# A change to a kernel

A Trainium2 kernel in raw Bass. Each change is traced through the code before it is run; then its result is given, and at the end why.

## The inputs

From the reference program:

~~~python
D_MODEL = 1024
BATCH = 1
SEQ = 1024
DEPTH = 1
PLE_DIM = 256
MLA_HEADS = 4
QK_NOPE_DIM = 128
QK_ROPE_DIM = 64
QK_HEAD_DIM = QK_NOPE_DIM + QK_ROPE_DIM
V_HEAD_DIM = 128
Q_LORA_RANK = 256
KV_LORA_RANK = 128
ROPE_THETA = 10000.0
MLA_WIDTH = MLA_HEADS * V_HEAD_DIM
Q_BLOCK = 128
MLSTM_HEADS = 4
MLSTM_HEAD_DIM = 128
MLSTM_WIDTH = MLSTM_HEADS * MLSTM_HEAD_DIM
CONV_WIDTH = 4
CHUNK = 64
D_MIX = MLA_WIDTH + MLSTM_WIDTH
IN_SIZES = (Q_LORA_RANK, KV_LORA_RANK, QK_ROPE_DIM, MLSTM_WIDTH, MLSTM_WIDTH, MLSTM_WIDTH, MLSTM_WIDTH, MLSTM_HEADS, MLSTM_HEADS)
D_IN = sum(IN_SIZES)
D_FF = ((8 * D_MODEL + 3 * 256 - 1) // (3 * 256)) * 256
EPS = 1e-6
N_MIXERS = 2
POOL_EXPAND = 2
D_POOL = POOL_EXPAND * D_MODEL
POOL_WINDOWS = (2, 4, 8, 16)
N_POOL_GROUPS = len(POOL_WINDOWS)
POOL_GROUP = D_POOL // N_POOL_GROUPS
HEAD_DIM = 64
N_HEADS = D_MODEL // HEAD_DIM
N_KV = 4
HPG = N_HEADS // N_KV
D_ATT = N_HEADS * HEAD_DIM
D_KV = N_KV * HEAD_DIM
N_BRANCH = 3
def setup_inputs(seed=0):
    out = dict(first_inputs(seed))
    for name, value in second_inputs(seed + 1).items():
        if name != "x":
            out[name + "_2"] = value
    return out
def setup_inputs(seed=0):
    import zlib
    import numpy as np
    out = dict(_drawn_inputs(seed))
    spreads = {}
    factors = {'q_norm': 5.979,
     'kv_norm': 3.629,
     'conv_b': 18.407,
     'gate_bias_i': 200.0,
     'ln_g_2': 21.896,
     'ln_b_2': 22.506,
     'pool_scale_2': 73.297,
     'mlstm_norm': 7.061}
    for name, (base, spread) in spreads.items():
        noise = np.random.default_rng([zlib.crc32(name.encode()), seed]).standard_normal(out[name].shape)
        drawn = base * np.exp(spread * noise) if base else spread * noise
        out[name] = __import__('jax').numpy.asarray(drawn.astype(out[name].dtype))
    for name, factor in factors.items():
        out[name] = (out[name] * factor).astype(out[name].dtype)
    return out
~~~

## The kernel

This version passes the check below. Parts that the changes do not touch are left out, as marked.

~~~python
from contextlib import ExitStack
import concourse.bass as bass
from concourse import mybir
F32 = mybir.dt.float32
F32R = mybir.dt.float32r
I32 = mybir.dt.int32
ACT = mybir.ActivationFunctionType
ALU = mybir.AluOpType
AX = mybir.AxisListType
P = 128
S = 1024
D = 1024
HALF = 512
# ... lines 14 to 22 left out
QLORA, KVLORA = 256, 128
# ... lines 24 to 29 left out
DP = 2048
GROUPS = 4
GW = DP // GROUPS
WINDOWS = (2, 4, 8, 16)
HALO = 16
# ... lines 35 to 46 left out
class Chain:
    def __init__(self, sem):
        self.sem, self.at = sem, 0
    def mark(self, instruction):
        instruction.then_inc(self.sem, 1)
        self.at = self.at + 1
    def wait(self, engine):
        engine.wait_ge(self.sem, self.at)
    def do(self, engine, instruction):
        self.mark(instruction)
        self.wait(engine)
def build(nc, a, out):
    ctx = ExitStack()
    with ctx:
        def sem(name):
            return ctx.enter_context(nc.semaphore(name))
        Z = 200 * KB + 8000
# ... lines 64 to 66 left out
        def at(name, shape, offset, dt=F32):
            return nc.alloc_sbuf_tensor_at(name, shape, dt, offset=base + offset)
        A, B, C, E, M = 56 * KB, 120 * KB, 152 * KB, 184 * KB, 200 * KB
        SLOT = [0, 16 * KB, 32 * KB, C, C + 16 * KB]
        S2 = SLOT[2]
        w_hi = [at(f"w_hi{s}", [P, 2048], SLOT[s], F32R) for s in range(5)]
        w_lo = [at(f"w_lo{s}", [P, 2048], SLOT[s] + 8 * KB, F32R) for s in range(5)]
# ... lines 74 to 93 left out
        pool_gain = col(16)
        inv_count = col(HALO)
# ... lines 96 to 207 left out
        x_sum = [(at(f"xs_hi{i}", [P, 4, HALF], A + 16 * KB * i, F32R),
                  at(f"xs_lo{i}", [P, 4, HALF], A + 16 * KB * i + 8 * KB, F32R)) for i in range(4)]
        xs_raw = [at(f"xs_raw{i}", [P, 4, HALF], A + 16 * KB * i + 8 * KB) for i in range(4)]
        x_row = [at(f"x_row{i}", [P, D], o) for i, o in enumerate(
            (SPARE, Z + 8320, SLOT[1], SLOT[1] + 4 * KB, SLOT[1] + 8 * KB, SLOT[1] + 12 * KB))]
        w_sum_first = at("w_sum_first", [P, 4, HALF], Z)
        x_copy = at("x_copy", [P, 4, HALF], Z)
        W1 = HALO + S
# ... lines 216 to 222 stand in the diff
        m_lo = at("m_lo", [P, 4, S], A, F32R)
        m_hi = at("m_hi", [P, 4, S], A + 16 * KB, F32R)
        g_hi = at("g_hi", [P, 4, S], C, F32R)
        g_lo = at("g_lo", [P, 4, S], C + 16 * KB, F32R)
        gt = at("gt", [P, 2, HALF], Z)
# ... lines 228 to 230 left out
        ln_dev = at("ln_dev", [P, 2, D], Z + 4 * KB)
        ps = ctx.enter_context(nc.psum_tensor("ps", [P, 8, HALF], F32))
# ... lines 233 to 235 left out
        x3_dram = nc.dram_tensor("x3_rows", [S, D], F32, kind="Internal").ap()
        m_dram = nc.dram_tensor("m_rows", [8, P, 2 * S], F32, kind="Internal").ap()
# ... lines 238 to 252 left out
        sq_ready, gates_abs, gates_log, gates_rows, gates_spilled = map(sem, (
            "sq_ready", "gates_abs", "gates_log", "gates_rows", "gates_spilled"))
        kpe_prod, kpe_shift, kpe_sum = map(sem, ("kpe_prod", "kpe_shift", "kpe_sum"))
        rot_ang, rot_sin = sem("rot_ang"), sem("rot_sin")
        conv_done, latent_ready = map(sem, ("conv_done", "latent_ready"))
        head_w, head_g, heads_in = sem("head_w"), sem("head_g"), sem("heads_in")
        act_head, dve_head = sem("act_head"), sem("dve_head")
        up_full, up_taken, qp_ready, mqkv_ready = map(sem, (
            "up_full", "up_taken", "qp_ready", "mqkv_ready"))
        s_full, nm_ready, probs_done, p_ready = map(sem, (
            "s_full", "nm_ready", "probs_done", "p_ready"))
        pt_full, pt_taken, o_full, o_taken = map(sem, ("pt_full", "pt_taken", "o_full", "o_taken"))
        st_full, mk_full, e_ready, dt_ready, ib_ready, st_ready, mk_nat, kw_ready, qin_ready = map(sem, (
            "st_full", "mk_full", "e_ready", "dt_ready", "ib_ready", "st_ready", "mk_nat", "kw_ready", "qin_ready"))
        num_full, num_taken, cn_full, cn_done = map(sem, (
            "num_full", "num_taken", "cn_full", "cn_done"))
        kpe_split, latent_split, heads_split, up_split = map(sem, (
            "kpe_split", "latent_split", "heads_split", "up_split"))
        hsq_ready, hvar_ready, hs_ready, ht_full = map(sem, ("hsq_ready", "hvar_ready", "hs_ready", "ht_full"))
        msplit_ready, mix_full, mix_taken, mix_used = map(sem, (
            "msplit_ready", "mix_full", "mix_taken", "mix_used"))
        gains_in, xblk_in, h1_ready, h1_spilled = map(sem, (
            "gains_in", "xblk_in", "h1_ready", "h1_spilled"))
        sd1_ready, sd2_ready = sem("sd1_ready"), sem("sd2_ready")
        down_full, silu_ready, hid_ready, hid_hi_ready, hid_split, y_added = map(sem, (
            "down_full", "silu_ready", "hid_ready", "hid_hi_ready", "hid_split", "y_added"))
        raw_in = [sem("raw_in0"), sem("raw_in1")]
        w_summed, w_split, std_full, prod_full, prod_copied, quad_summed = map(sem, (
            "w_summed", "w_split", "std_full", "prod_full", "prod_copied", "quad_summed"))
        fs_raw, fs_hi_ready, fs_split = map(sem, ("fs_raw", "fs_hi_ready", "fs_split"))
        hid_stored = sem("hid_stored")
        hid_back = [sem("hid_back0"), sem("hid_back1")]
        p_in, pt2_full, p_hi_ready, p_split, pp_full, pp_taken = map(sem, (
            "p_in", "ple_t_full", "p_hi_ready", "p_split", "pp_full", "pp_taken"))
        h2_normed = sem("h2_normed")
        pg_full, sig_ready, x3_ready, x3_hi_ready, x3_split = map(sem, (
# ... lines 289 to 298 stand in the diff
            "ln_mean", "ln_shift", "ln_normed", "ln_gained", "out_ready", "pool_rows_ready", "out_stored"))
        dve_own = Chain(sem("dve_own"))
        act_own = Chain(sem("act_own"))
        T_OUT, T_PLE, T_PG, T_POOL = 10, 14, 15, 19
# ... lines 303 to 306 left out
        pw_in, pw_grp, pw_out = a["pool_w_in_2"][0], a["pool_w_grp_2"][0], a["pool_w_out_2"][0]
# ... lines 308 to 311 left out
        def wcols(s, k, m):
            c = k * 256 + m * P
            return w_hi[s][:, c:c + P], w_lo[s][:, c:c + P]
        N_QUADS = 2 * FG - 2
        POOL_QUADS = 16
        LAST_Q = N_QUADS + POOL_QUADS - 1
        ORDER = (0, 1, 2, 3, 4, 5, 6)
        bank_of = (0, 1, 2, 3, 0, 2, 3)
        FIRST_ORDER = (0, 4, 1, 2, 3, 5, 6)
        def quad_full(q, o):
# ... lines 322 to 332 stand in the diff
            return raw_w[r][:, k, :].rearrange("p (k n) -> p k n", k=4)[:, :, c * P:(c + 1) * P]
        def raw_landed(t):
# ... lines 335 to 340 left out
        def sp_program(sp):
            def load(t, sources):
                for h in range(2):
                    sp.wait_ge(parted[h], t)
                    src, view = sources(h)
                    sp.dma_start(view, src).then_inc(staged[h], 16)
            def cols_tile(w, c0):
                return lambda h: (half_cols(w, h, c0), stage[:, h, :].rearrange("p (k n) -> p k n", k=4))
            def rows_tile(w, r0):
                return lambda h: (half_rows(w, h, r0), stage[:, h, :])
            def x_rows(t):
                sp.dma_start(x_nat[:, t, :], a["x"][0, t * P:(t + 1) * P, :]).then_inc(rows_in[t], 16)
            def column(dst, src):
                sp.dma_start(dst, src, **SMALL).then_inc(cols_in, 16)
            src, view = zip(*(cols_tile(w_in, 0)(h) for h in range(2)))
            for t in range(2):
                x_rows(t)
            for h in range(2):
                sp.dma_start(view[h], src[h]).then_inc(staged[h], 16)
# ... lines 360 to 416 left out
            def load_raw(r, sources):
                for h in range(2):
                    src, view = sources(h)
                    sp.dma_start(view, src).then_inc(raw_in[r], 16)
# ... lines 421 to 459 left out
            sp.wait_ge(prod_full, 7 * N_QUADS - 6)
            hid_load(0, 0)
            sp.wait_ge(prod_full, 7 * N_QUADS - 2)
# ... lines 463 to 471 left out
            sp.wait_ge(prod_full, 7 * N_QUADS)
# ... lines 473 to 475 left out
            sp.wait_ge(quad_summed, 4 * N_QUADS)
# ... lines 477 to 482 left out
            sp.wait_ge(w_split, 7 * N_QUADS + 8 + 4 * FG - 4)
            load(T_PLE, rows_tile(w_pp, 0))
# ... lines 485 to 495 stand in the diff
            load(T_PG, cols_tile(w_pg, 0))
            for j in range(1, 4):
                load(T_PG + j, cols_tile(w_pg, 256 * j))
            for h in range(2):
                sp.wait_ge(parted[h], T_POOL)
            load_raw(0, raw_cols(0, pw_in, pool_col(0)))
            def x3_store(t, done):
                sp.wait_ge(xr_ready, t + 1)
# ... lines 504 to 510 left out
            for i in range(8):
                for q in (2 * i + 2, 2 * i + 3):
                    if q < POOL_QUADS:
                        sp.wait_ge(w_split, blocks_split(N_QUADS + q - 2) + 7)
                        load_raw(q % 2, raw_cols(q % 2, pw_in, pool_col(q)))
# ... lines 516 to 547 stand in the diff
                earlier = sum(e < t for e in POOL_BIAS)
                if t in POOL_BIAS:
                    sp.wait_ge(pool_rows_ready, earlier + 1)
# ... lines 551 to 554 left out
        def half(n):
            return slice(n * HALF, (n + 1) * HALF)
        def pool_program(pool):
# ... lines 558 to 566 left out
            own.mark(g.affine_select(out=causal[:], in_=causal[:], compare_op=ALU.is_ge, fill=NEG,
# ... lines 568 to 657 left out
            def split_block(slot, src):
# ... lines 659 to 661 left out
                g.tensor_tensor(view(lo), src, view(hi).bitcast(F32), ALU.subtract).then_inc(w_split, 1)
# ... lines 663 to 692 left out
            product_blocks(3, 1, lambda o: pool.wait_ge(prod_full, o + 1))
            start = pool_hi.at
            with pool.Fori(2, FG, 1) as i:
                pool_hi.at = start + 14 * (i - 2)
                for r in range(2):
                    product_blocks(2 * i + r, r, lambda o: pool.wait_ge(prod_full, 7 * (2 * i + r - 3) + o + 1))
# ... lines 699 to 704 left out
            pool.wait_ge(prod_full, 7 * N_QUADS - 3)
            down_blocks(0, 0)
            pool.wait_ge(prod_full, 7 * N_QUADS)
# ... lines 708 to 730 left out
            pool.wait_ge(pg_full, 12)
            pool.wait_ge(w_summed, 4 * N_QUADS + 4)
# ... lines 733 to 742 stand in the diff
                    if o in SUM_AT:
                        pool.wait_ge(w_summed, 4 * (N_QUADS + q) + SUM_AT[o])
                    pool.wait_ge(prod_full, quad_full(N_QUADS + q - 1, o))
                    src = (wblock(3 - q % 2, o // 6, 0 if o == 0 else 1) if o in (0, 4, 6)
                           else w_sum[q % 2][:, SUM_OF[o], :])
                    split_block(o, src)
            for q in range(1, POOL_QUADS):
                pool_blocks(q)
            for i in range(GROUPS):
                if i:
                    pool.wait_ge(out_tile_used, i)
                part(T_POOL + 3 * i, (1 + 3 * i) % 2, landed(T_POOL + 3 * i))
                if i:
                    pool.wait_ge(out_full, 16 * i)
                else:
                    pool.wait_ge(prod_full, quad_full(LAST_Q, 3))
                part(T_POOL + 3 * i + 1, (2 + 3 * i) % 2, landed(T_POOL + 3 * i + 1))
                pool.wait_ge(grp_full, 8 * i + 8)
                part(T_POOL + 3 * i + 2, (3 + 3 * i) % 2, landed(T_POOL + 3 * i + 2))
# ... lines 762 to 768 left out
        def pe_program(pe):
            mm, tr = nc.tensor.matmul, nc.tensor.transpose
# ... lines 771 to 1027 left out
            def quad(q, bank0, factors, order=ORDER, sums=None):
                for i, o in enumerate(order):
# ... lines 1030 to 1038 left out
                    three(ps[:, bank0 + bank_of[o], :], terms, start=(o < 4), onto=(o >= 4)).then_inc(prod_full, 1)
# ... lines 1040 to 1052 left out
            with pe.Fori(2, FG, 1) as g:
                pe.wait_ge(silu_ready, 4 * g)
                pe.wait_ge(quad_summed, 8 * g - 12)
                quad(2 * g - 2, 0, factors)
                pe.wait_ge(hid_ready, 4 * g)
                pe.wait_ge(quad_summed, 8 * g - 8)
# ... lines 1059 to 1104 left out
            for j in range(16):
# ... lines 1106 to 1108 left out
                ts = slice(n * HALF, (n + 1) * HALF)
                terms = [(w_hi[1][:, k * 1024 + m * P:k * 1024 + (m + 1) * P],
                          w_lo[1][:, k * 1024 + m * P:k * 1024 + (m + 1) * P],
                          p_hi[:, k, ts], p_lo[:, k, ts]) for k in range(2)]
                three(ps[:, j % 4, :], terms).then_inc(pp_full, 1)
# ... lines 1114 to 1120 stand in the diff
            pe.wait_ge(rows_split, 32 + 2 * TB)
            for i in range(4):
                tile_ready(T_PG + i)
                for j in range(4):
# ... lines 1125 to 1127 left out
                    if i >= 2:
                        pe.wait_ge(sig_ready, 4 * (i - 2) + j + 1)
                    proj_t(b, i % 2, j % 2, j // 2, h2_hi, h2_lo).then_inc(pg_full, 1)
                    if i == 3 and j == 2:
                        pe.wait_ge(sig_ready, 12)
# ... lines 1133 to 1163 stand in the diff
            for i in range(1, 8):
                q = N_QUADS + 2 * i
                pe.wait_ge(c11_ready, i)
                pe.wait_ge(quad_summed, 4 * q - 4)
                quad(q, 0, x_factors)
                pe.wait_ge(zs_ready, 4 * i)
                pe.wait_ge(quad_summed, 4 * q)
                quad(q + 1, 4, x_factors)
            for g in range(GROUPS):
# ... lines 1173 to 1188 stand in the diff
                        terms = [(w_hi[s][:, k * 512 + m * P:k * 512 + (m + 1) * P],
                                  w_lo[s][:, k * 512 + m * P:k * 512 + (m + 1) * P],
                                  m_hi[:, k, ts], m_lo[:, k, ts]) for k in range(4)]
                        three(ps[:, b, :], terms).then_inc(grp_full, 1)
                for hf in range(2):
                    for r in range(2):
                        tile_ready(T_POOL + 3 * g + 1 + r)
# ... lines 1196 to 1198 left out
                        for j in range(8 * hf, 8 * hf + 8):
                            t, n = j // 2, j % 2
                            if r == 0 and hf == 0:
                                pe.wait_ge(gt_ready, n8 + j + 1)
                            elif r == 0:
                                pe.wait_ge(y2_added, n16 + j - 7)
                            terms = []
                            for k in range(2):
                                ts, c = slice(t * P, (t + 1) * P), k * 1024 + n * HALF
                                terms.append((g_hi[:, 2 * r + k, ts], g_lo[:, 2 * r + k, ts],
                                              w_hi[s][:, c:c + HALF], w_lo[s][:, c:c + HALF]))
# ... lines 1210 to 1214 left out
        def act_program(act):
# ... lines 1216 to 1225 left out
            for q in range(TB // 2):
                x_norm(2 * q)
                x_norm(2 * q + 1)
                for t in (2 * q, 2 * q + 1):
                    for j in range(2):
                        act.wait_ge(rows_full, 2 * t + j + 1)
                        f(u_hi[:, 4 * j:4 * j + 4, t * P:(t + 1) * P],
                          ps[:, 4 + 2 * (t % 2) + j, :].rearrange("p (k n) -> p k n", k=4),
                          ACT.Copy).then_inc(rows_hi, 1)
# ... lines 1235 to 1239 left out
            for n in range(2):
                for m in range(2):
                    act.wait_ge(in_full, 2 * n + m + 1)
                    f(c_q[:, m, half(n)], ps[:, 2 * n + m, :], ACT.Copy).then_inc(in_taken, 1)
            for n in range(2):
                act.wait_ge(in_full, 5 + n)
                f(c_kv[:, half(n)], ps[:, 4 + n, :], ACT.Copy).then_inc(in_taken, 1)
            for n in range(2):
# ... lines 1248 to 1253 left out
                f(f_row[:, half(n)], ps[96:96 + HEADS, b, :], ACT.Copy).then_inc(in_taken, 1)
# ... lines 1255 to 1258 left out
            f(k_tmp[0:64, :], k_pe[64:P, :], ACT.Copy).then_inc(kpe_shift, 1)
            def raw_rows(c):
                for n in range(2):
# ... lines 1262 to 1265 left out
                    f(raw[:, c % 2, CONV - 1 + n * HALF:CONV - 1 + (n + 1) * HALF], ps[:, q % 8, :],
                      ACT.Copy).then_inc(in_taken, 1)
# ... lines 1268 to 1277 left out
            f(k_pe[64:P, :], k_pe[0:64, :], ACT.Copy).then_inc(act_head, 1)
# ... lines 1279 to 1283 left out
            for j in range(4):
                act.wait_ge(in_full, 24 + j + 1)
                width = QLORA if j < 2 else KVLORA
                sd = sd_q if j < 2 else sd_kv
                f(sd[:, half(j % 2)], ps[:, j, :], ACT.Sqrt, bias=EPS, scale=1.0 / width).then_inc(in_taken, 1)
            act.wait_ge(gates_spilled, 64)
            for q in range(28, 36):
                act.wait_ge(in_full, q + 1)
                t, c = 2 * (q % 4), 2 * P * ((q - 28) // 4)
                f(m_v[:, t:t + 2, c:c + 2 * P], ps[:, q % 8, :].rearrange("p (t n) -> p t n", t=2),
                  ACT.Copy).then_inc(in_taken, 1)
# ... lines 1295 to 1302 left out
            def head_copies(h, first=False):
# ... lines 1304 to 1306 left out
                f(mq_h[:], m_qk[:, bass.ds(h, 1), :], ACT.Copy).then_inc(mqkv_ready, 1)
                f(mk_h[:], m_qk[:, bass.ds(h + 4, 1), :], ACT.Copy, scale=MH_SCALE).then_inc(mqkv_ready, 1)
            def copy_values(h, first=False):
                if not first:
                    act.wait_ge(cn_full, 8 * h)
                f(vo[:, :, 0:P], m_v[:, :, bass.ds(h * P, P)], ACT.Copy).then_inc(mqkv_ready, 1)
            def take_queries(h):
                for j in (0, 1):
                    act.wait_ge(up_full, 8 * h + j + 1)
                    f(q_n_hi[:, half(j)], ps[:, j, :], ACT.Copy, scale=QK_SCALE).then_inc(up_taken, 1)
# ... lines 1317 to 1400 left out
            def take_f(t):
                for j in range(2):
                    act.wait_ge(rows_full, 16 + 2 * t + j + 1)
                    f(f_part[j][t // 4][0][:, :, (t % 4) * P:(t % 4 + 1) * P],
                      ps[:, 4 + 2 * (t % 2) + j, :].rearrange("p (k n) -> p k n", k=4),
                      ACT.Copy).then_inc(rows_hi, 1)
# ... lines 1407 to 1423 left out
            for k in range(4):
                act.wait_ge(fs_raw, 3 * k + 3)
                for i in (1, 0, 2):
                    f(f_sum[i][0][:, k, :], f_raw[i][:, k, :], ACT.Copy).then_inc(fs_hi_ready, 1)
# ... lines 1428 to 1431 left out
            f(f_sum[3][0][:], f_raw[3][:], ACT.Copy).then_inc(fs_hi_ready, 1)
            def copy_products(q, bank0, copies):
                for j, o in enumerate((0, 2, 3)):
                    act.wait_ge(prod_full, quad_full(q, o))
                    f(copies[:, j, :], ps[:, bank0 + bank_of[o], :], ACT.Copy).then_inc(prod_copied, 1)
            def silu_quad(q, bank0, dst, done):
                act.wait_ge(quad_summed, 4 * q + 2)
                f(dst[:, 3, :], dst[:, 3, :], ACT.Silu).then_inc(done, 1)
                act.wait_ge(prod_full, quad_full(q, 4))
                f(dst[:, 0, :], ps[:, bank0, :], ACT.Silu).then_inc(done, 1)
                for j, b in enumerate((2, 1)):
                    act.wait_ge(quad_summed, 4 * q + 3 + j)
                    f(dst[:, b, :], dst[:, b, :], ACT.Silu).then_inc(done, 1)
            def gate_quad(q, g, first=False):
                if first:
                    act.wait_ge(fs_split, 4)
                else:
                    act.wait_ge(quad_summed, 4 * q - 2)
# ... lines 1450 to 1452 left out
            def up_quad(q):
                act.wait_ge(quad_summed, 4 * q - 2)
# ... lines 1455 to 1460 left out
            def hid_part(j, r):
                for b in range(4):
                    f(hid_hi[r][:, b % 2, half(b // 2)], hid_in[r][:, b, :], ACT.Copy).then_inc(hid_hi_ready, 1)
            act.wait_ge(hid_back[0], 16)
            hid_part(0, 0)
            act.wait_ge(prod_full, 7 * N_QUADS - 2)
# ... lines 1467 to 1480 left out
            def h2_part(t):
                for j in range(2):
                    act.wait_ge(rows_full, 32 + 2 * t + j + 1)
                    f(h2_hi[:, 4 * j:4 * j + 4, t * P:(t + 1) * P],
                      ps[:, 4 + 2 * (t % 2) + j, :].rearrange("p (k n) -> p k n", k=4),
                      ACT.Copy).then_inc(rows_hi, 1)
            for t in range(TB - 1):
                h2_norm(t)
            for j in range(4):
                act.wait_ge(pt2_full, j + 1)
                f(p_hi[:, j // 2, half(j % 2)], ps[:, j, :], ACT.Copy).then_inc(p_hi_ready, 1)
# ... lines 1492 to 1495 left out
            for j in range(16):
                act.wait_ge(pp_full, j + 1)
                f(pp[:, j // 2, half(j % 2)], ps[:, j % 4, :], ACT.Copy).then_inc(pp_taken, 1)
# ... lines 1499 to 1501 left out
            def x3_part(j):
                act.wait_ge(x3_ready, j + 1)
                m, n = 2 * (j // 4) + j % 2, (j // 2) % 2
                f(x_part[m // 4, n][0][:, m % 4, :], x_raw[:, m, half(n)], ACT.Copy).then_inc(x3_hi_ready, 1)
            def take_row(t):
# ... lines 1507 to 1546 stand in the diff
                    later_copies(q, 0)
                    act.wait_ge(xr_last, 32)
                else:
                    act.wait_ge(quad_summed, 4 * q - 2)
                    copy_products(q, 0, x_copy)
                    act.wait_ge(m_stored[0], 16 * i)
                act.wait_ge(prod_full, quad_full(q, 4))
                f(u_row[0][:, HALO:HALO + HALF], ps[:, 0, :], ACT.Copy).then_inc(c11_ready, 1)
                act.wait_ge(quad_summed, 4 * q + 2)
# ... lines 1556 to 1574 stand in the diff
            for t in range(TB):
                act.wait_ge(ln_mean, t + 1)
# ... lines 1577 to 1583 left out
        def dve_program(dve):
            v = nc.vector
            own = dve_own
            def half(n):
                return slice(n * HALF, (n + 1) * HALF)
# ... lines 1589 to 1859 left out
            def quad_sums(q, bank0, copies, dst, sums=None, times=None):
                dve.wait_ge(prod_full, quad_full(q, 1))
                dve.wait_ge(prod_copied, 3 * q + 1)
                v.tensor_tensor(copies[:, 3, :], copies[:, 0, :], ps[:, bank0 + 1, :], ALU.add).then_inc(quad_summed, 1)
                dve.wait_ge(prod_copied, 3 * q + 3)
                own.do(dve, v.tensor_tensor(copies[:, 1, :], copies[:, 1, :], copies[:, 2, :], ALU.add))
                dve.wait_ge(quad_summed, 4 * q + 1)
                v.tensor_tensor(dst[3], copies[:, 3, :], copies[:, 1, :], ALU.add).then_inc(quad_summed, 1)
                if times:
                    dve.wait_ge(quad_summed, 4 * q + 2)
# ... lines 1870 to 1872 left out
                if times:
                    dve.wait_ge(prod_full, quad_full(q, 4))
                    v.tensor_tensor(dst[0], ps[:, bank0, :], silu_g[:, 0, :], ALU.mult).then_inc(hid_ready, 1)
                for j, b in enumerate((2, 1)):
                    dve.wait_ge(prod_full, quad_full(q, 5 + j))
                    v.tensor_tensor(dst[b], copies[:, 3, :], ps[:, bank0 + 2 + j, :], ALU.add).then_inc(quad_summed, 1)
                    if times:
                        dve.wait_ge(quad_summed, 4 * q + 3 + j)
# ... lines 1881 to 1941 left out
            def x3_low(j):
                i, m, n = X3_SPLIT.index(j), 2 * (j // 4) + j % 2, (j // 2) % 2
                dve.wait_ge(x3_hi_ready, i + 1)
                x_h, x_l = x_part[m // 4, n]
                v.tensor_tensor(x_l[:, m % 4, :], x_raw[:, m, half(n)], x_h[:, m % 4, :].bitcast(F32),
                                ALU.subtract).then_inc(x3_split, 1)
            for j in range(16):
# ... lines 1949 to 1953 left out
                dve.wait_ge(sig_ready, j + 1)
                own.do(dve, v.tensor_tensor(x_raw[o], sig[:, j % 2, :], x_raw[o], ALU.mult))
                own.do(dve, v.tensor_tensor(x_raw[o], x_raw[o], h2_lo[o].bitcast(F32), ALU.add))
                v.tensor_tensor(x_raw[o], x_raw[o], h2_hi[o].bitcast(F32), ALU.add).then_inc(x3_ready, 1)
# ... lines 1958 to 1960 left out
            dve.wait_ge(x3_ready, 16)
            def x_sums(i, k):
                if i == 0:
                    ins = v.tensor_tensor(xs_raw[0][:, k, :], x_raw[:, k, half(1)], x_raw[:, k, half(0)], ALU.subtract)
                elif i == 1:
                    ins = v.tensor_tensor(xs_raw[1][:, k, :], x_raw[:, 4 + k, half(1)], xs_raw[0][:, k, :], ALU.subtract)
                elif i == 2:
                    ins = v.tensor_tensor(xs_raw[2][:, k, :], x_raw[:, 4 + k, half(1)], x_raw[:, k, half(1)], ALU.subtract)
                else:
                    ins = v.tensor_tensor(xs_raw[3][:, k, :], x_raw[:, 4 + k, half(0)], xs_raw[1][:, k, :], ALU.subtract)
                ins.then_inc(xs_ready, 1)
            for j in range(3):
                if j:
# ... lines 1974 to 1985 stand in the diff
                block_sums(N_QUADS + q, w_sum[q % 2], 3 - q % 2)
            dve.wait_ge(xr_full, TB)
            pool_sums(1)
            dve.wait_ge(xr_last, 32)
# ... lines 1990 to 2006 stand in the diff
                if i:
                    for c in range(2):
                        dve.wait_ge(m_stored[c], 16 * i)
                quad_sums(q, 0, x_copy, rows, None if i == 7 else lambda: pool_sums(2 * i + 2))
                dve.wait_ge(c11_ready, i + 1)
                dve.wait_ge(quad_summed, 4 * q + 4)
                window_rows(i, 0)
                window_rows(i, 1)
# ... lines 2015 to 2021 stand in the diff
                                       neg_inv_d, ALU.add, ALU.mult).then_inc(ln_mean, 1)
            def row_shift(t):
# ... lines 2024 to 2031 left out
            def gain_deviations(t):
                dve.wait_ge(ln_mean, t + 1)
                own.mark(v.scalar_tensor_tensor(ln_dev[:, t % 2, :], y2[:, t, :], neg_mean[:, t:t + 1], ln_gain[:],
                                                ALU.add, ALU.mult))
            def scale_deviations(t):
                dve.wait_ge(row_sd, 16 + t + 1)
# ... lines 2038 to 2049 stand in the diff
                for j in range(8):
                    m, n = j % 4, j // 4
# ... lines 2052 to 2058 stand in the diff
                                    ALU.subtract).then_inc(g_split, 1)
                for j in range(16):
                    q, t = 16 * g + j, j // 2
                    dve.wait_ge(out_full, q + 1)
                    rows = y2[:, t, half(j % 2)]
                    if g == 0:
                        dve.wait_ge(y2_in, 64)
                    else:
                        dve.wait_ge(y2_added, q - 15)
                    if g < GROUPS - 1:
                        v.tensor_tensor(rows, ps[:, j % 8, :], rows, ALU.add).then_inc(y2_added, 1)
                        if j in (3, 6, 9, 12):
                            pool_rows_lo(g + 1, (j - 3) // 3)
# ... lines 2072 to 2126 left out
~~~

## The check

Each version is built for the chip and then run in the instruction-level simulator with its race detector on. The run must end, and the outputs must be finite and agree with the reference within bounds. A version can fail by a data race, a semaphore race, a deadlock, NaN or inf, wrong values, a read of memory that it has not written, or a refusal by the build. The simulator fills memory that was never written with NaN and refuses most reads of bytes that still belong to an earlier tile.

## Change 1, to the kernel above

~~~diff
--- before.py
+++ after.py
@@ -216,7 +216,6 @@
         u_row = [at("u_row0", [P, W1], Z + 8320), at("u_row1", [P, W1], C + 8 * KB + 8 * W1)]
         z_buf = at("z_buf", [P, 4, HALF], C)
         win = at("win", [P, 2, W1], C + 8 * KB)
-        fix = at("fix", [P, HALO], Z + 8320 + 4 * W1)
         y2 = at("y2", [P, TB, D], A + 32 * KB)
         m_in = at("m_in", [P, 4, S], B)
         z_in = at("z_in", [P, 2, 4, HALF], B + 16 * KB)
@@ -289,10 +288,11 @@
             "pg_full", "sig_ready", "x3_ready", "x3_hi_ready", "x3_split"))
         out_full, y2_added, out_tile_used = map(sem, ("out_full", "y2_added", "out_tile_used"))
         xr_full, xr_ready, xr_stored, xr_last = map(sem, ("xr_full", "xr_ready", "xr_stored", "xr_last"))
-        xs_ready, xs_hi_ready, xs_split, xs_pool = map(sem, ("xs_ready", "xs_hi_ready", "xs_split", "xs_pool"))
+        xs_ready, xs_hi_ready, xs_split = map(sem, ("xs_ready", "xs_hi_ready", "xs_split"))
         c11_ready, pm_ready, zs_ready, z_stored = map(sem, ("c11_ready", "pm_ready", "zs_ready", "z_stored"))
         m_stored = [sem("m_stored0"), sem("m_stored1")]
-        m_back, z_back, y2_in = map(sem, ("m_back", "z_back", "y2_in"))
+        m_back = [sem("m_back0"), sem("m_back1")]
+        z_back, y2_in = sem("z_back"), sem("y2_in")
         pm_hi_ready, pm_split = sem("pm_hi_ready"), sem("pm_split")
         grp_full, gt_ready, g_hi_ready, g_split = map(sem, ("grp_full", "gt_ready", "g_hi_ready", "g_split"))
         ln_mean, ln_shift, ln_normed, ln_gained, out_ready, pool_rows_ready, out_stored = map(sem, (
@@ -322,11 +322,13 @@
             return 7 * q + (FIRST_ORDER.index(o) if isinstance(q, int) and q == N_QUADS else o) + 1
         def blocks_split(q):
             return 8 + 7 * q + (4 * FG if isinstance(q, int) and q >= N_QUADS else 0)
+        PHASE = (1, 3, 2, 0)
         def pool_col(q):
-            return 256 * (q // 2) + DP * (q % 2)
+            return GW * PHASE[q // 4] + 256 * (q // 2 % 2) + DP * (q % 2)
         def pool_landed(q):
             return 32 * ((17, 16)[q % 2] + q // 2 + 1)
         SUM_ORDER = (0, 1, 3, 2)
+        ROW_BANK = (0, 2, 4, 6, 4, 6, 2, 4)
         X3_SPLIT = [j for j in range(16) if not (j < 8 and j % 4 >= 2)]
         def wblock(t, c, k):
             r = 0 if t < 2 else (t - 1) % 2
@@ -485,11 +487,11 @@
             def grp_load(g):
                 grp = pw_grp.rearrange("g c d -> (g c) d")
                 load(T_POOL + 3 * g, lambda h: (
-                    grp[GW * g + 256 * h:GW * g + 256 * h + 256, :].rearrange("(k p) n -> p k n", p=P),
+                    grp[GW * PHASE[g] + 256 * h:GW * PHASE[g] + 256 * h + 256, :].rearrange("(k p) n -> p k n", p=P),
                     stage[:, h, :].rearrange("p (k n) -> p k n", k=2)))
             def m_load(g):
                 for e in range(2):
-                    sp.dma_start(m_in[:, 2 * e:2 * e + 2, :].rearrange("p c n -> p (c n)"), m_dram[2 * g + e]).then_inc(m_back, 16)
+                    sp.dma_start(m_in[:, 2 * e:2 * e + 2, :].rearrange("p c n -> p (c n)"), m_dram[2 * g + e]).then_inc(m_back[e], 16)
             def z_load(g):
                 for e in range(2):
                     sp.dma_start(z_in[:, e, :, :].rearrange("p b n -> p (b n)"), z_dram[2 * g + e]).then_inc(z_back, 16)
@@ -516,32 +518,39 @@
                 if i == 7:
                     sp.wait_ge(w_split, blocks_split(LAST_Q) + 7)
                     grp_load(0)
+                    for c in range(2):
+                        sp.wait_ge(m_stored[c], 16 * 2)
+                    sp.wait_ge(prod_full, quad_full(LAST_Q, 0))
+                    m_load(0)
                 for c in range(2):
                     sp.wait_ge(pm_ready, 2 * i + c + 1)
                     sp.dma_start(m_dram[i][:, c * S:(c + 1) * S], u_row[c][:, HALO:W1]).then_inc(m_stored[c], 16)
                 if i == 7:
-                    for c in range(2):
-                        sp.wait_ge(m_stored[c], 16 * 8)
-                    sp.wait_ge(prod_full, quad_full(LAST_Q, 0))
-                    m_load(0)
+                    sp.wait_ge(z_stored, 16 * 2)
+                    sp.wait_ge(prod_full, quad_full(LAST_Q, 4))
+                    z_load(0)
                 sp.wait_ge(zs_ready, 4 * i + 4)
                 sp.dma_start(z_dram[i], z_buf[:].rearrange("p b n -> p (b n)")).then_inc(z_stored, 16)
-            sp.wait_ge(z_stored, 16 * 8)
+            def out_load(g, r):
+                load(T_POOL + 3 * g + 1 + r, rows_tile(pw_out, GW * PHASE[g] + 256 * r))
             sp.wait_ge(prod_full, quad_full(LAST_Q, 6))
-            z_load(0)
+            out_load(0, 0)
             sp.wait_ge(xr_last, 32)
             for b in range(4):
                 rows = x3_dram[2 * b * P:2 * (b + 1) * P, :].rearrange("(t p) n -> p t n", p=P)
                 sp.dma_start(y2[:, 2 * b:2 * b + 2, :], rows).then_inc(y2_in, 16)
-            for g in range(GROUPS):
-                if g:
-                    grp_load(g)
-                    sp.wait_ge(pm_split, 4 * g)
-                    m_load(g)
-                    sp.wait_ge(gt_ready, 8 * g)
-                    z_load(g)
-                load(T_POOL + 3 * g + 1, rows_tile(pw_out, GW * g))
-                load(T_POOL + 3 * g + 2, rows_tile(pw_out, GW * g + 256))
+            out_load(0, 1)
+            for c in range(2):
+                sp.wait_ge(m_stored[c], 16 * 8)
+            sp.wait_ge(z_stored, 16 * 8)
+            for g in range(1, GROUPS):
+                grp_load(g)
+                sp.wait_ge(pm_split, 4 * g)
+                m_load(g)
+                sp.wait_ge(gt_ready, 8 * g)
+                z_load(g)
+                out_load(g, 0)
+                out_load(g, 1)
             sp.dma_start(ln_gain[:], a["ln_g_2"][0].partition_broadcast(P)).then_inc(gains_in, 16)
             sp.dma_start(ln_bias[:], a["ln_b_2"][0].partition_broadcast(P)).then_inc(gains_in, 16)
             for t in STORE_ORDER:
@@ -733,10 +742,7 @@
             for o in FIRST_ORDER:
                 src = wblock(3, o // 6, 0 if o == 0 else 1) if o in (0, 4, 6) else w_sum_first[:, SUM_OF[o], :]
                 split_block(o, src)
-            for j in (2, 3):
-                i = SUM_ORDER[j]
-                pool.wait_ge(xs_hi_ready, 4 * j + 4)
-                g.tensor_tensor(x_sum[i][1][:], xs_raw[i][:], x_sum[i][0][:].bitcast(F32), ALU.subtract).then_inc(xs_pool, 1)
+            pool.wait_ge(xs_split, 3)
             def pool_blocks(q):
                 pool.wait_ge(raw_in[q % 2], pool_landed(q))
                 for o in range(7):
@@ -1114,7 +1120,7 @@
                 if j in H2_AFTER:
                     h2_transposed(H2_AFTER[j])
             def x3_rows(t):
-                b = 2 * (t % 2) + 4 * (t // 4)
+                b = ROW_BANK[t]
                 for k in range(KD):
                     last = tr(ps[:, b + k // 4, (k % 4) * P:(k % 4 + 1) * P], x_raw[:, k, t * P:(t + 1) * P], ident[:])
                 last.then_inc(xr_full, 1)
@@ -1133,31 +1139,33 @@
                         pe.wait_ge(x3_ready, 14)
                         x3_rows(0)
                         x3_rows(1)
-            pe.wait_ge(xr_ready, 1)
+            pe.wait_ge(sig_ready, 14)
             x3_rows(2)
-            pe.wait_ge(xr_ready, 2)
-            x3_rows(3)
-            pe.wait_ge(sig_ready, 16)
-            pe.wait_ge(x3_ready, 16)
-            x3_rows(4)
-            x3_rows(5)
             x_factors = (x_part[0, 0], x_sum[1], x_sum[0], x_sum[2], x_part[1, 0], x_part[1, 1], x_sum[3])
             def x_sums(o):
                 if o == 0:
                     pe.wait_ge(x3_split, 11)
-                    pe.wait_ge(xr_ready, 4)
+                    pe.wait_ge(xr_ready, 1)
                 if o == 4:
-                    pe.wait_ge(xr_ready, 6)
-                    x3_rows(6)
-                    x3_rows(7)
+                    pe.wait_ge(sig_ready, 16)
+                    x3_rows(3)
+                    pe.wait_ge(x3_ready, 16)
+                    pe.wait_ge(xr_ready, 3)
+                    x3_rows(4)
+                if o == 1:
+                    for t in (5, 6, 7):
+                        pe.wait_ge(xr_ready, t - 1)
+                        x3_rows(t)
                 if o in (1, 2):
                     pe.wait_ge(xs_split, o)
+                if o == 2:
+                    pe.wait_ge(xr_ready, 7)
                 if o == 3:
-                    pe.wait_ge(xs_pool, 2)
+                    pe.wait_ge(xs_split, 3)
                 if o == 5:
                     pe.wait_ge(x3_split, 12)
                 if o == 6:
-                    pe.wait_ge(xs_pool, 1)
+                    pe.wait_ge(xs_split, 4)
             quad(N_QUADS, 0, x_factors, FIRST_ORDER, x_sums)
             pe.wait_ge(xr_ready, 8)
             quad(N_QUADS + 1, 4, x_factors)
@@ -1173,16 +1181,26 @@
                 n8, n16 = 8 * g, 16 * g
                 tile_ready(T_POOL + 3 * g)
                 s = (1 + 3 * g) % 2
-                for n in range(2):
+                if g == 0:
+                    pe.wait_ge(c11_ready, 8)
+                    pe.wait_ge(quad_summed, 4 * LAST_Q)
+                    for k in range(4):
+                        pe.wait_ge(pm_split, k + 1)
+                        for m in range(4):
+                            c = k * 512 + m * P
+                            x_h, x_l = m_hi[:, k, 0:HALF], m_lo[:, k, 0:HALF]
+                            mm(ps[:, m, :], w_hi[s][:, c:c + P], x_h, start=(k == 0), stop=False)
+                            mm(ps[:, m, :], w_hi[s][:, c:c + P], x_l, start=False, stop=False)
+                            last = mm(ps[:, m, :], w_lo[s][:, c:c + P], x_h, start=False, stop=(k == 3))
+                            if k == 3:
+                                last.then_inc(grp_full, 1)
+                for n in range(1 if g == 0 else 0, 2):
                     for m in range(4):
                         b = 4 * n + m
-                        if n == 0 and m == 0:
+                        if n == 0 and m == 0 and g:
                             pe.wait_ge(pm_split, 4 * g + 4)
                         if g:
                             pe.wait_ge(y2_added, n16 - 8 + b + 1)
-                        elif b == 0:
-                            pe.wait_ge(c11_ready, 8)
-                            pe.wait_ge(quad_summed, 4 * LAST_Q)
                         elif b == 4:
                             pe.wait_ge(zs_ready, 32)
                         ts = slice(n * HALF, (n + 1) * HALF)
@@ -1507,40 +1525,48 @@
                 act.wait_ge(xr_full, t + 1)
                 if t == 6:
                     act.wait_ge(xr_stored, 16 * 6)
-                b = 2 * (t % 2) + 4 * (t // 4)
+                b = ROW_BANK[t]
                 f(x_row[t % 6][:], psf[:, b * HALF:(b + 2) * HALF], ACT.Copy, scale=ALPHA).then_inc(xr_ready, 1)
             for j in range(16):
                 act.wait_ge(pg_full, j + 1)
                 if j >= 2:
                     act.wait_ge(x3_ready, j - 1)
+                if j == 15:
+                    take_row(0)
+                    take_row(1)
                 f(sig[:, j % 2, :], ps[:, j % 8, :], ACT.Sigmoid).then_inc(sig_ready, 1)
                 if j in X3_SPLIT and j < 15:
                     x3_part(j)
-            take_row(0)
-            take_row(1)
-            x3_part(15)
             take_row(2)
-            take_row(3)
             def x_sum_hi(j):
                 i = SUM_ORDER[j]
                 for k in range(4):
                     act.wait_ge(xs_ready, 4 * j + k + 1)
                     f(x_sum[i][0][:, k, :], xs_raw[i][:, k, :], ACT.Copy).then_inc(xs_hi_ready, 1)
-            x_sum_hi(0)
-            x_sum_hi(1)
-            take_row(4)
-            take_row(5)
             act.wait_ge(w_split, blocks_split(N_QUADS) + 7)
             act.wait_ge(prod_full, quad_full(N_QUADS, 0))
             f(x_copy[:, 0, :], ps[:, 0, :], ACT.Copy).then_inc(prod_copied, 1)
-            x_sum_hi(2)
-            x_sum_hi(3)
+            take_row(3)
+            take_row(4)
+            x_sum_hi(0)
+            x_sum_hi(1)
+            take_row(5)
             take_row(6)
             take_row(7)
+            x_sum_hi(2)
+            x3_part(15)
+            x_sum_hi(3)
             def later_copies(q, bank0):
                 for j, o in ((1, 2), (2, 3)):
                     act.wait_ge(prod_full, quad_full(q, o))
                     f(x_copy[:, j, :], ps[:, bank0 + o, :], ACT.Copy).then_inc(prod_copied, 1)
+            def pool_rows_hi(g):
+                if g:
+                    act.wait_ge(grp_full, 8 * g)
+                for k in range(4):
+                    if k % 2 == 0:
+                        act.wait_ge(m_back[k // 2], 16 * g + 16)
+                    f(m_hi[:, k, :], m_in[:, k, :], ACT.Copy).then_inc(pm_hi_ready, 1)
             for i in range(8):
                 q = N_QUADS + 2 * i
                 if i == 0:
@@ -1556,19 +1582,17 @@
                 copy_products(q + 1, 4, x_copy)
                 if i:
                     act.wait_ge(z_stored, 16 * i)
+                if i == 7:
+                    pool_rows_hi(0)
                 silu_quad(q + 1, 4, z_buf, zs_ready)
-            def pool_rows_hi(g):
-                act.wait_ge(m_back, 32 * g + 32)
-                if g:
-                    act.wait_ge(grp_full, 8 * g)
-                for k in range(4):
-                    f(m_hi[:, k, :], m_in[:, k, :], ACT.Copy).then_inc(pm_hi_ready, 1)
-            pool_rows_hi(0)
             for g in range(GROUPS):
                 for j in range(8):
                     act.wait_ge(gt_ready, 8 * g + j + 1)
                     if g and j == 0:
                         act.wait_ge(out_full, 16 * g)
+                    elif j == 0:
+                        act.wait_ge(m_stored[1], 16 * 8)
+                        act.wait_ge(z_stored, 16 * 8)
                     f(g_hi[:, j % 4, half(j // 4)], gt[:, j % 2, :], ACT.Copy).then_inc(g_hi_ready, 1)
                 if g + 1 < GROUPS:
                     pool_rows_hi(g + 1)
@@ -1974,12 +1998,18 @@
                     dve.wait_ge(xs_ready, 4 * j)
                 for k in range(4):
                     x_sums(SUM_ORDER[j], k)
-            for j in (1, 0):
+            def x_sum_lo(j):
+                i = SUM_ORDER[j]
                 dve.wait_ge(xs_hi_ready, 4 * j + 4)
-                dve.wait_ge(xs_ready, 12)
-                v.tensor_tensor(x_sum[j][1][:], xs_raw[j][:], x_sum[j][0][:].bitcast(F32), ALU.subtract).then_inc(xs_split, 1)
+                v.tensor_tensor(x_sum[i][1][:], xs_raw[i][:], x_sum[i][0][:].bitcast(F32), ALU.subtract).then_inc(xs_split, 1)
+            dve.wait_ge(xs_ready, 12)
+            x_sum_lo(1)
+            x_sum_lo(0)
             for k in range(4):
                 x_sums(2, k)
+            dve.wait_ge(xs_ready, 16)
+            x_sum_lo(3)
+            x_sum_lo(2)
             x3_low(15)
             def pool_sums(q):
                 dve.wait_ge(raw_in[q % 2], pool_landed(q))
@@ -1990,17 +2020,23 @@
             for c in range(2):
                 own.do(dve, v.memset(u_row[c][:, 0:HALO], 0.0))
             def window_rows(i, c):
-                width, src, reach = WINDOWS[i // 2], u_row[c], 1
-                for step in range(i // 2 + 1):
-                    dst = win[:, step % 2, :]
+                width, src, reach = WINDOWS[PHASE[i // 2]], u_row[c], 1
+                for step in range(PHASE[i // 2] + 1):
+                    dst = win[:, (step + c * (PHASE[i // 2] + 1)) % 2, :]
                     own.do(dve, v.tensor_tensor(dst[:, reach * 2 - 1:W1], src[:, reach * 2 - 1:W1],
                                                 src[:, reach - 1:W1 - reach], ALU.add))
                     src, reach = dst, reach * 2
-                first, rest = slice(HALO, HALO + width), slice(HALO + width, W1)
-                own.mark(v.tensor_tensor(fix[:, 0:width], src[:, first], inv_count[:, 0:width], ALU.mult))
-                own.do(dve, v.scalar_tensor_tensor(u_row[c][:, rest], src[:, rest], 1.0 / width, u_row[c][:, rest],
-                                                   ALU.mult, ALU.subtract))
-                v.tensor_tensor(u_row[c][:, first], fix[:, 0:width], u_row[c][:, first], ALU.subtract).then_inc(pm_ready, 1)
+                first = slice(HALO, HALO + width)
+                own.do(dve, v.scalar_tensor_tensor(src[:, first], src[:, first], float(width), inv_count[:, 0:width],
+                                                   ALU.mult, ALU.mult))
+                v.scalar_tensor_tensor(u_row[c][:, HALO:W1], src[:, HALO:W1], 1.0 / width, u_row[c][:, HALO:W1],
+                                       ALU.mult, ALU.subtract).then_inc(pm_ready, 1)
+            def pool_rows_lo(g, k):
+                dve.wait_ge(pm_hi_ready, 4 * g + k + 1)
+                v.tensor_tensor(m_lo[:, k, :], m_in[:, k, :], m_hi[:, k, :].bitcast(F32), ALU.subtract).then_inc(pm_split, 1)
+            def first_rows_lo():
+                for k in range(4):
+                    pool_rows_lo(0, k)
             rows = [u_row[b % 2][:, HALO + HALF * (b // 2):HALO + HALF * (b // 2 + 1)] for b in range(4)]
             for i in range(8):
                 q = N_QUADS + 2 * i
@@ -2015,7 +2051,7 @@
                 if i:
                     dve.wait_ge(z_stored, 16 * i)
                 quad_sums(q + 1, 4, x_copy, [z_buf[:, b, :] for b in range(4)],
-                          None if i == 7 else lambda: pool_sums(2 * i + 3))
+                          first_rows_lo if i == 7 else lambda: pool_sums(2 * i + 3))
             def row_mean(t):
                 dve.wait_ge(y2_added, 16 * GROUPS - 16 + 2 * t + 2)
                 v.scalar_tensor_tensor(neg_mean[:, t:t + 1], row_sums[:, 2 * t:2 * t + 1], row_sums[:, 2 * t + 1:2 * t + 2],
@@ -2038,12 +2074,6 @@
                 own.do(dve, v.reciprocal(stat_c[:, t:t + 1], stat_b[:, t:t + 1]))
                 v.scalar_tensor_tensor(y2[:, t, :], ln_dev[:, t % 2, :], stat_c[:, t:t + 1], ln_bias[:],
                                        ALU.mult, ALU.add).then_inc(out_ready, 1)
-            def pool_rows_lo(g, k):
-                dve.wait_ge(pm_hi_ready, 4 * g + k + 1)
-                v.tensor_tensor(m_lo[:, k, :], m_in[:, k, :], m_hi[:, k, :].bitcast(F32), ALU.subtract).then_inc(pm_split, 1)
-            dve.wait_ge(prod_full, quad_full(LAST_Q, 2))
-            for k in range(4):
-                pool_rows_lo(0, k)
             for g in range(GROUPS):
                 n8 = 8 * g
                 dve.wait_ge(z_back, 32 * g + 32)
@@ -2052,7 +2082,7 @@
                     dve.wait_ge(grp_full, n8 + j + 1)
                     if n8 + j >= 2:
                         dve.wait_ge(g_split, n8 + j - 1)
-                    v.scalar_tensor_tensor(gt[:, j % 2, :], ps[:, j, :], pool_gain[:, 4 * g + m:4 * g + m + 1],
+                    v.scalar_tensor_tensor(gt[:, j % 2, :], ps[:, j, :], pool_gain[:, 4 * PHASE[g] + m:4 * PHASE[g] + m + 1],
                                            z_in[:, m // 2, m % 2 + 2 * n, :], ALU.mult, ALU.mult).then_inc(gt_ready, 1)
                     dve.wait_ge(g_hi_ready, n8 + j + 1)
                     v.tensor_tensor(g_lo[:, m, half(n)], gt[:, j % 2, :], g_hi[:, m, half(n)].bitcast(F32),
~~~

### Trace

1. Hunks in order. `fix` is removed. `xs_pool` is dropped, `m_back` splits into two semaphores, and `PHASE=(1,3,2,0)` permutes the pool groups through `pool_col`, `grp_load`, `out_load`, `WINDOWS` and `pool_gain`. `ROW_BANK` gives new PSUM banks to `x3_rows`. SP moves `m_load(0)`, `z_load(0)` and `out_load(0,0)` earlier. Pool loses two subtractions, which DVE takes with `xs_split` 3 and 4. PE interleaves rows 3..7 into quad N_QUADS and runs group 0, n=0 with k outermost. ACT reorders `take_row`, `x_sum_hi`, `x3_part(15)` and `pool_rows_hi(0)`. DVE rewrites `window_rows` and runs `first_rows_lo` inside the last `quad_sums`.

2. Is the permutation consistent? For q=0..3, PHASE[0]=1: `512 + 256*(q//2%2) + DP*(q%2)` gives 512, 2560, 768, 2816. For q=15 it is 0+256+2048. Row pair i belongs to phase group i//2, and its window is `WINDOWS[PHASE[i//2]]`. `m_load(g)` and `z_load(g)` take DRAM entries 2g and 2g+1, the same two pairs. Group weights, output rows and gain all use PHASE[g]. Each group adds into y2, so order changes only rounding. The mapping agrees everywhere it is printed.

3. PSUM banks for rows: (0,2,4,6,4,6,2,4), each with its successor. Rows 0 and 1 take banks 0..3 after `sig_ready, 12`, and pg 8..11 were their last users. Row 2 takes 4,5 after `sig_ready, 14`. In `x_sums(4)`, row 3 takes 6,7 after sig 16, and row 4 takes 4,5 after `xr_ready, 3`. In `x_sums(1)`, row 5 (6,7) waits xr_ready 4, row 6 (2,3) waits 5 while its predecessor row 1 needed 2, and row 7 (4,5) waits 6 while row 4 needed 5. No bank is rewritten before ACT reads it.

4. Do quad blocks meet those rows? FIRST_ORDER is 0,4,1,2,3,5,6 on banks 0,0,1,2,3,2,3. Block 0 waits xr_ready 1. Block 1 uses bank 1, free since row 0. Block 2 waits `xr_ready, 7`, so row 6 has left 2,3, and block 3 follows it. The transposes between blocks 0 and 4 touch 4..7 only, so bank 0's written bits stay. Quad N_QUADS+1 waits xr_ready 8.

5. Can PE and ACT lock? ACT at j=15 wants rows 0 and 1; PE issues them before pg 15 and they need only x3_ready 14, from sigmoids 0..13. ACT then does row 2 and copies block 0. PE's block 4 wants sig 16, xr_ready 3 and presumably that copy (the wait is in unprinted lines); none needs row 3. ACT takes rows 3 and 4, x_sum_hi(0) and (1), then row 5. PE's row 7 waits for row 5, whose transpose precedes it. The hi copies need xs_ready 8, which DVE gives after x3_ready 16. Row 6 needs `xr_stored` 96 from SP stores; their exact place is left out, but the printed `x3_store` waits for `xr_ready, t + 1`. No cycle appears.

6. x sums: xs_raw[i] has the same bytes as x_sum[i] low. xs_raw[0] feeds sum 1 and xs_raw[1] feeds sum 3; both are read by xs_ready 12, which DVE waits for before `x_sum_lo(1)` and `x_sum_lo(0)`. xs_split 1 is sum 1 for o=1, 2 is sum 0 for o=2, 3 is `x_sum_lo(3)`, so i=2, for o=3, and 4 is i=3 for o=6. Each matches x_factors. `x_sum_lo(3)` needs hi 16; ACT's x_sum_hi(3) needs xs_ready 16, issued by DVE before. Pool's wait for xs_split 3 needs nothing further from Pool, as N_QUADS is already split.

7. window_rows. The corrected slice is src·width·inv_count, then everything is multiplied by 1/width: the old value up to rounding. Both are two-input SBUF operations from partition 0, legal on VectorE, and `own.do` orders the in-place head before the full read. Does channel 1 overwrite a window still being read? For p=1, channel 0 ends in win[1] and channel 1 starts in win[0]. For p=3, 0 ends in 1 and 1 starts in 0. For p=2, 0 ends in 0 and 1 starts in 1. For p=0, they use 0 and 1. A later step reuses the final buffer only after an own-semaphore wait on an instruction issued behind that read, in a strict FIFO engine. The next pair begins in win[0], while channel 1 ended in (2p+1)%2 = 1.

8. `m_load(0)` at i=7 waits `m_stored[c]` 32. Could a partial count meet it? Store i follows pm_ready, whose rows waited m_stored 16·i, so stores of one c never overlap and 96 is already reached. It reads m_dram[0] and [1], while stores go to [7]. Its input gate, quad_full(LAST_Q,0), is the old one. PE reaches that without m_dram[7], so delaying those stores locks nothing.

9. `z_load(0)` now waits quad_full(LAST_Q,4) instead of 6. z_in is B+16K. Blocks 5 and 6 still read x_part[1,1] and x_sum[3]. x_sum[3] is at A+48K, outside. Where x_part[1,1] lies is in left-out lines, so this stays the unproved point. m_in at B is gated by o=0, x_part[0,0], which fits B+16K being x_part[1,0]. The DRAM side, z_stored 32, is serialised by `z_stored, 16 * i`.

10. ACT's pool_rows_hi(0) writes A+16K..A+32K, the bytes of x_sum[1]. It comes after copy_products saw o=3, so o=1 has finished. DVE's m_lo covers x_sum[0] (o=2) and follows `prod_copied, 3 * q + 3`. DVE waits for pm_hi_ready before its last two sums, and ACT raises it before `silu_quad`, needing only m_back from step 8. No cycle. m_back[e] has one DMA per trip, and reload waits pm_split 4g.

11. PE group 0, n=0: banks 0..3, after c11_ready 8 and quad_summed 4·LAST_Q, so all readers of those banks are done. DVE then reads 5..7. Each bank has its own start at k=0. Twelve products per bank match the old three-term sum, and column c = k·512+m·P is the same. grp_full rises by 4, then n=1 adds 4 after zs_ready 32, whose silus follow every bank 4..7 read.

12. g_hi covers z_buf and win, and g_lo covers win's tail and u_row1. The ordering formerly given by m_back/z_back is restored by ACT's `m_stored[1], 16 * 8` and `z_stored, 16 * 8` before the first g_hi; g_lo waits g_hi_ready. SP issues those stores before any wait on group output. The later `m_load(g)` waits follow both 128 counts. `out_load(0,0)` is still gated by `parted`.

13. Weighing: banks, counts and buffer reuse close. The riskiest new access is the z_in load under the tail of the last quad, gated by `sp.wait_ge(prod_full, quad_full(LAST_Q, 4))`; it holds if x_part[1,1] lies elsewhere. Next is g_hi over z_buf, closed by the two 128 waits. A pass is expected, with a data race on z_in the leading alternative.

Verdict before the run: it passes the check (chance of passing: 82 in 100).

### Result

The version passed the check. It also gave the right result on a Trainium2 chip.

## Why change 1 passed

A near version failed with a data race:

~~~text
RaceCondition: Single-core race (core 0)
WRITE(win_224) without proper synchronization with prior op READ(win_224) which is DVE instruction #1199, but this WRITE is only synchronized with DVE instructions through #1198.
Prior Instruction I-13066 : DVE TensorScalarPtr wait:S[dve_own]>=303 out=[dt.float32@u_row0_221_set+16:[[1040, 128], [1, 1024]]] in=[dt.float32@win_224_set+16:[[2080, 128], [1, 1024]], 0.125, dt.float32@u_row0_221_set+16:[[1040, 128], [1, 1024]]] op0=AluOpType.mult reverse0=False op1=AluOpType.subtract reverse1=False apply_transpose=False is_tensor_scalar_addr=False is_scalar_tensor_tensor=True is_tensor_tensor_scan=False negate_second_output=False  update:S[pm_ready]++1
[cut]
~~~

From that version to this one:

~~~diff
--- before.py
+++ after.py
@@ -1591,4 +1591,7 @@
                     if g and j == 0:
                         act.wait_ge(out_full, 16 * g)
+                    elif j == 0:
+                        act.wait_ge(m_stored[1], 16 * 8)
+                        act.wait_ge(z_stored, 16 * 8)
                     f(g_hi[:, j % 4, half(j // 4)], gt[:, j % 2, :], ACT.Copy).then_inc(g_hi_ready, 1)
                 if g + 1 < GROUPS:
@@ -2020,5 +2023,5 @@
                 width, src, reach = WINDOWS[PHASE[i // 2]], u_row[c], 1
                 for step in range(PHASE[i // 2] + 1):
-                    dst = win[:, step % 2, :]
+                    dst = win[:, (step + c * (PHASE[i // 2] + 1)) % 2, :]
                     own.do(dve, v.tensor_tensor(dst[:, reach * 2 - 1:W1], src[:, reach * 2 - 1:W1],
                                                 src[:, reach - 1:W1 - reach], ALU.add))
~~~

The easiest place to break was `window_rows`. Its last instruction reads all of `src[:, HALO:W1]` and increments only `pm_ready`, so the DVE chain `dve_own` does not cover that read when channel 1 begins.

The near version used `dst = win[:, step % 2, :]` for both channels. The message's 0.125 means width 8, so `PHASE` value 2 and three steps: channel 0 ends in win slot 0 and its final instruction, #1199, reads it. Channel 1's step 0 would write slot 0 with synchronization only through #1198, so it is likely the unnamed WRITE. Width 2, with one step, has the same clash; it was not run separately. Widths 4 and 16 end in slot 1, so they do not have it.

The passing line starts channel 1 at `(step + c * (PHASE[i // 2] + 1)) % 2`: slot 1 for width 8. Slot 0 is rewritten one step later, after `own.do` has waited for an instruction issued behind the read. The deciding rule: issue order alone does not cover a prior DVE read; a semaphore wait that reaches it or a later DVE compute instruction, or an explicit drain, must stand between. The skill page gives VectorE a strict FIFO queue.

The kernel before the change was protected because its reads of `src` ended in `own.mark` and `own.do`; only the `fix` subtraction stayed outside the chain.

The trace in hindsight. The forecast was right. Step 7 decided it: it asked whether channel 1 overwrites a window still being read, listed start and end slots for all four phases, and noted that reuse comes only after an own-semaphore wait on a later instruction. Recounted, channel 1 always ends in slot (2p+1)%2 = 1, as written. Step 9 left open where `x_part[1,1]` lies, and step 5 rested on left-out SP lines for the stores behind `xr_stored`. The pass settles the `z_in` doubt for the simulator's race detector, and shows that the row order ends without deadlock there. Step 13 ranked the `z_in` load as the riskiest access, while the near version broke in `win`.

To carry over. When the last reader of a ping-pong buffer moves off the engine's own semaphore chain, take each step count's parity and check that the next user's first write goes to the other slot.
